# A change to a kernel

A Trainium2 kernel in raw Bass. Each change is traced through the code before it is run; then its result is given, and at the end why.

## The inputs

From the reference program:

~~~python
D_MODEL = 1024
BATCH = 1
SEQ = 256
DEPTH = 2
CHUNK = 64
N_A_LAYERS = DEPTH // 2
N_B_LAYERS = DEPTH - N_A_LAYERS
M_HEADS = 4
M_QK_DIM = D_MODEL // (2 * M_HEADS)
M_V_DIM = D_MODEL // M_HEADS
M_QK_WIDTH = M_HEADS * M_QK_DIM
M_V_WIDTH = M_HEADS * M_V_DIM
M_IN_WIDTH = 2 * M_QK_WIDTH + 2 * M_V_WIDTH + 2 * M_HEADS
GATE_SOFTCAP = 15.0
MH_NORM_EPS = 1e-6
A_HEADS = 16
A_KV_HEADS = 4
A_HEAD_DIM = D_MODEL // A_HEADS
A_GROUP = A_HEADS // A_KV_HEADS
A_KV_WIDTH = A_KV_HEADS * A_HEAD_DIM
WINDOW = 128
WINDOW_CHUNKS = WINDOW // CHUNK
ROPE_THETA = 10000.0
N_EXPERTS = 16
N_GROUPS = 4
EXPERTS_PER_GROUP = N_EXPERTS // N_GROUPS
TOP_K = 2
D_FF_EXPERT = D_MODEL // 2
DN_ALPHA = (2.0 * DEPTH) ** 0.25
DN_BETA = (8.0 * DEPTH) ** -0.25
LN_EPS = 1e-5
kernel_name = 'yoco_mlstm_swa_sink_grouped_moe_deepnorm'
~~~

The reference program's inputs, by name, type and shape:

~~~text
x: float32 [1, 256, 1024]
w_in_a: float32 [1, 1024, 3080]
b_gates_a: float32 [1, 8]
mh_norm_a: float32 [1, 1024]
w_out_a: float32 [1, 1024, 1024]
w_kv_shared: float32 [1024, 512]
w_q_b: float32 [1, 1024, 1024]
sinks_b: float32 [1, 16]
w_out_b: float32 [1, 1024, 1024]
w_router: float32 [1024, 16]
b_router: float32 [16]
w_gu: float32 [2, 16, 1024, 1024]
w_down: float32 [2, 16, 512, 1024]
ln_g: float32 [2, 2, 1024]
ln_b: float32 [2, 2, 1024]
~~~

## The kernel

This version passes the check below. Parts that the changes do not touch are left out, as marked.

~~~python
import concourse.bass as bass
from concourse import mybir
from contextlib import ExitStack
F32 = mybir.dt.float32
I32 = mybir.dt.int32
BF16 = mybir.dt.bfloat16
ACT = mybir.ActivationFunctionType
ALU = mybir.AluOpType
AX_X = mybir.AxisListType.X
SEQ, D = 256, 1024
P = 128
NT = SEQ // P
KC = D // P
HALF = 512
M_HEADS, M_V = 4, 256
M_QK = 128
QK_W, V_W = M_HEADS * M_QK, M_HEADS * M_V
A_HEADS, A_KV, DH, CHUNK = 16, 4, 64, 64
PAIRS = A_HEADS // 2
KV_W = A_KV * DH
EXPERTS, GROUPS, FF = 16, 4, 512
# ... lines 22 to 24 left out
BLOCK = 32
GW = 32 + M_HEADS
START = 2
ROUND_OPS = 6
QUADS = EXPERTS // 4
# ... lines 30 to 32 left out
TOP = 2
LN_EPS, MH_EPS = 1e-5, 1e-6
LOW = -1.0e30
TAKEN = 2.0e30
RING = 22
U_QK, U_V, U_O, U_WO = 0, 4, 8, 12
U_MOE = [16, 122]
U_KV, U_Q, U_WOB = 112, 114, 118
# ... lines 41 to 44 left out
def build(nc, x, w_in_a, b_gates_a, mh_norm_a, w_out_a, w_kv_shared, w_q_b, sinks_b, w_out_b,
          w_router, b_router, w_gu, w_down, ln_g, ln_b, rope, out):
    ctx = ExitStack()
    with ctx:
        def sb(name, shape, dt=F32):
            return ctx.enter_context(nc.sbuf_tensor(name, shape, dt))
        def sem(name):
            return ctx.enter_context(nc.semaphore(name))
        ring = [sb(f"ring{n}", [P, 2, D]) for n in range(RING)]
        ident = sb("ident", [P, P])
        tri = sb("tri", [P, P])
        misc = sb("misc", [P, 8])
        ones, token_no, b_gate, extra_f = misc[:, 0:1], misc[:, 1:2], misc[0:GW, 2:3], misc[:, 4:8]
        rank16 = sb("rank16", [P, EXPERTS])
        rank4 = rank16[:, EXPERTS - GROUPS:EXPERTS]
# ... lines 60 to 63 left out
        hT = sb("hT", [P, KC, SEQ])
        bufA = sb("bufA", [P, 2048])
        bufB = sb("bufB", [P, 2048])
        bufC = sb("bufC", [P, 1536])
        v_shift = sb("v_shift", [P, NT, KV_W])
        w_rt = sb("w_rt", [P, KC, EXPERTS])
        b_rt = sb("b_rt", [P, EXPERTS])
        sink = sb("sink", [P, A_HEADS // 2])
        cs = sb("cs", [P, NT, DH])
        st = sb("st", [P, 160])
# ... lines 74 to 92 left out
        pick = [bufC[:, n * 256:(n + 1) * 256].rearrange("p (t e s) -> p t e s", t=NT, e=4) for n in range(2)]
# ... lines 94 to 102 left out
        r_logit = bufC[:, 1376:1408]
        r_prob = bufC[:, 1408:1440].rearrange("p (t e) -> p t e", t=NT)
        r_sums = bufC[:, 1440:1472].rearrange("p (n e) -> p n e", n=2)
        w_norm = [v_shift[:, 1, 128:256].rearrange("p (k e) -> p k e", k=KC), w_rt]
        norm_col = sb("norm_col", [P, 2, 2, KC])
        w_sum = sb("w_sum", [P, 2, 2, EXPERTS])
        r_sel = st[:, 64:96].rearrange("p (t e) -> p t e", t=NT)
        r_a = st[:, 96:128].rearrange("p (t e) -> p t e", t=NT)
        r_s = st[:, 128:160]
        ro = bufC[:, 1280:1376].rearrange("p (a n) -> p a n", a=3)
        r_low = ro[:, 0, :].rearrange("p (t e) -> p t e", t=NT)
        r_cut = ro[:, 1, :].rearrange("p (t e) -> p t e", t=NT)
        oh = ro[:, 2, :].rearrange("p (t e) -> p t e", t=NT)
        top8 = sb("top8", [P, NT, 8])
        seek = sb("seek", [P, NT, 8])
        pos = sb("pos", [P, EXPERTS, NT])
        lane_no = sb("lane_no", [P, P])
        block_no = sb("block_no", [P, EXPERTS])
        gate = sb("gate", [P, EXPERTS, NT])
        extra = sb("extra", [P, 2], I32)
        ln = st[:, 0:40].rearrange("p (t n) -> p t n", t=NT)
# ... lines 124 to 129 stand in the diff
        ring_in = [sem(f"ring_in{n}") for n in range(RING)]
        freed = sem("freed")
        x_in = [[sem(f"x_in{j}{t}") for t in range(NT)] for j in range(2)]
        gates_w_in, params_in = sem("gates_w_in"), sem("params_in")
        rows_in, rows_part, rows_ready = sem("rows_in"), sem("rows_part"), sem("rows_ready")
        gate_zero = sem("gate_zero")
        consts, counted = sem("consts"), sem("counted")
        cols_in, router_ready, summed, x_dve, sums_done = (
            sem("cols_in"), sem("router_ready"), sem("summed"), sem("x_dve"), sem("sums_done"))
        turned = sem("turned")
        hT_dve, hT_act = sem("hT_dve"), sem("hT_act")
        qk_sb = sem("qk_sb")
        gates_done, gates_read = sem("gates_done"), sem("gates_read")
        v_done, v_sb = sem("v_done"), sem("v_sb")
# ... lines 144 to 151 left out
        mix_done = sem("mix_done")
        ln_rows, ln_std_in, ln_std, ln_ready = sem("ln_rows"), sem("ln_std_in"), sem("ln_std"), sem("ln_ready")
# ... lines 154 to 159 stand in the diff
        heT_sb, back_sb = sem("heT_sb"), sem("back_sb")
        mh_used, num_sb, std_ready, rms_in, rms_std, gated = (
# ... lines 162 to 165 left out
        ov = [{n: sem(f"ov{l}_{n}") for n in ("w_in", "w_used", "pick", "x", "xs", "gu", "silu", "he", "t",
# ... lines 167 to 174 left out
        dch, ach = sem("dch"), sem("ach")
        stored = sem("stored")
        block = ctx.enter_context(nc.Block())
        def slot(i):
            return ring[i % RING], ring_in[i % RING]
# ... lines 180 to 186 stand in the diff
        def _(sp):
            def free_slot(i):
# ... lines 189 to 272 left out
        def _(pool):
# ... lines 274 to 306 left out
            for hd in range(M_HEADS):
                pool.wait_ge(w_exp, hd + 1)
                for blk in range(2):
                    d = wts[:, hd, 256 * blk:256 * blk + P]
                    nc.gpsimd.tensor_tensor(d, d, tri[:, :], ALU.mult).then_inc(w_masked, 1)
# ... lines 312 to 318 left out
        def _(pe):
            mm = nc.tensor.matmul
# ... lines 321 to 330 left out
            def stay_awake(bank, n):
                for _ in range(n):
                    mm(pb[bank][:, :], ident[:, :], ident[:, 0:1].to_broadcast([P, HALF]), start=True, stop=True)
            def turn_sum(l, t, j):
                pe.wait_ge(summed, 4 * l + 2 * t + j + 1)
# ... lines 336 to 346 stand in the diff
                    turn(h, n, t, j, bank0)
            def wait_hT(n, t):
                pe.wait_ge(hT_act, 3 * n + t + 2)
                if t:
                    pe.wait_ge(hT_dve, n + 1)
            def project(i0, t, c, bank, done, between={}, frees=False):
                for k in range(KC):
                    if k in between:
                        between[k]()
                    if t == 0 and c == 0 and k % 2 == 0:
                        need(i0 + k // 2)
                    last = mm(pb[bank][:, :], hT[:, k, t * P:(t + 1) * P],
                              slot(i0 + k // 2)[0][:, k % 2, c * HALF:(c + 1) * HALF], start=k == 0, stop=k == KC - 1)
                    if frees and k == 0:
                        last.then_inc(freed, 1)
                    if t == 1 and c == 1 and k in (1, 3, 5):
                        last.then_inc(freed, 1)
                last.then_inc(done, 1)
# ... lines 365 to 367 left out
            def ln_bcast(l, which, g0, b0):
                r = 2 * l + which
                for c in range(2):
                    bcast_row(g0 + c, r, c)
# ... lines 372 to 387 stand in the diff
            for j in range(2):
                for t in range(NT):
                    pe.wait_ge(x_in[j][t], 16)
                    turn(h, 0, t, j, 4)
            for k in range(KC):
                if k % 2 == 0:
                    need(U_QK + k // 2)
                if k % 4 == 0:
                    pe.wait_ge(hT_act, 1 + k // 2)
                    pe.wait_ge(hT_dve, 1)
# ... lines 398 to 463 left out
            for c in range(2):
                project(U_WO, 0, c, c, mix_done, frees=c == 0)
            pe.wait_ge(gated, 2)
            for j in range(2):
# ... lines 468 to 511 stand in the diff
                            last = nc.tensor.transpose(to, rows_of(h, t, k), table)
                        else:
                            last = mm(to, rows_of(h, t, k), table, start=True, stop=True)
                    last.then_inc(x_got, 1)
                def gate_up(u):
                    m, g = u // 4, u % 4
                    pe.wait_ge(he_ready, E0 + u)
                    for k in range(KC):
# ... lines 520 to 522 left out
                            need(u_gu(l, u) + k // 2)
                        if g == 0 and k % 4 == 0:
# ... lines 525 to 532 stand in the diff
                                      slot(u_gu(l, u) + k // 2)[0][:, k % 2, :]
                                      .rearrange("p (a c n) -> p c a n", a=2, c=2)[:, c],
                                      start=k == 0, stop=k == KC - 1)
                        if k % 2:
                            last.then_inc(freed, 1)
                def turn_table(m):
                    pe.wait_ge(pickg_ready, Q0 + (m + 1))
                    if m < QUADS - 1:
                        pe.wait_ge(x_sb, x_before(l, m + 1) + 4)
# ... lines 542 to 545 left out
                def down(u):
                    pe.wait_ge(heT_sb, E0 + (u + 1))
                    for t in range(NT):
                        pe.wait_ge(y_sb[t], (E0 + u) * 2 - START)
# ... lines 550 to 564 left out
                def scatter(m):
                    pe.wait_ge(back_sb, Q0 + (m + 1))
                    for t in range(NT):
                        pe.wait_ge(y_sb[t], (E0 + 4 * m) * 2 + (8 - START))
                        for c in range(2):
                            ins = mm(pb[4 + 2 * t + c][:, :], back[:, t * P:(t + 1) * P],
                                     ye[t][:, c * HALF:(c + 1) * HALF], start=False, stop=m == QUADS - 1,
# ... lines 572 to 580 stand in the diff
                    u, more = 4 * m, m + 1 < QUADS
# ... lines 582 to 694 left out
            def score(t):
                pe.wait_ge(qT_sb, 4 * t + 4)
                for (tt, par, jj) in SC_ORDER:
# ... lines 698 to 700 left out
                    for gg in range(2):
                        for ci in range(2):
                            g, c = 2 * jj + gg, 2 * t + ci
                            lo = max(0, c - 1) * CHUNK
                            hi = (c + 1) * CHUNK
# ... lines 706 to 746 left out
            project(U_WOB, 0, 0, 0, mix_done, {4: second_scores})
            project(U_WOB, 0, 1, 1, mix_done, {2: lambda: turn_probs(4), 4: lambda: attend(4),
                                            6: lambda: turn_probs(6)})
# ... lines 750 to 757 stand in the diff
            A = nc.scalar.activation
            n_ach = [0]
            def link(ins):
                n_ach[0] += 1
                ins.then_inc(ach, 1)
                act.wait_ge(ach, n_ach[0])
            for first in (x_sb, silu_done):
                act.sem_inc(first, START)
# ... lines 766 to 774 left out
            def take_hT(n, t, bank0):
                for j in range(t, 2):
                    act.wait_ge(turned, 4 * n + 2 * t + j + 1)
                    A(hT[:, 4 * j:4 * j + 4, t * P:(t + 1) * P],
                      pb[bank0 + 2 * t + j][:, :].rearrange("p (k n) -> p k n", k=4), ACT.Copy).then_inc(hT_act, 1)
            def ln_std_part(n, t):
                act.wait_ge(ln_std_in, NT * n + t + 1)
                A(ln[:, t, 15:16], ln[:, t, 14:15], ACT.Sqrt).then_inc(ln_std, 1)
# ... lines 783 to 802 left out
            for g in range(8):
                act.wait_ge(freed, U_V)
                A(qkT[:, g, :], pb[g // 2][:, (g % 2) * SEQ:(g % 2 + 1) * SEQ], ACT.Copy,
                  scale=1.0 if g < 4 else float(M_QK) ** -0.5).then_inc(qk_sb, 1)
# ... lines 807 to 813 left out
            for n, bank in enumerate((5, 6, 7, 4)):
                act.wait_ge(v_done, n + 1)
                A(val[:, n // 2, (n % 2) * HALF:(n % 2 + 1) * HALF], pb[bank][:, :], ACT.Copy).then_inc(v_sb, 1)
            act.wait_ge(d2a, 2)
            A(st[:, 8:16], st[:, 8:16], ACT.Exp).then_inc(a2d, 1)
            for hd in range(M_HEADS):
                act.wait_ge(w_arg, 2 * hd + 2)
                A(wts[:, hd, :], wts[:, hd, :], ACT.Exp).then_inc(w_exp, 1)
            def o_gate(n, bank):
                act.wait_ge(o_done, n + 1)
                A(gate_o[:, n // 2, (n % 2) * HALF:(n % 2 + 1) * HALF], pb[bank][:, :], ACT.Sigmoid).then_inc(o_sb, 1)
# ... lines 825 to 828 left out
            for hd in range(M_HEADS):
                act.wait_ge(num_done, hd + 1)
                for t in range(NT):
                    c = t * M_HEADS + hd
                    A(wts[:, hd, t * P:t * P + M_V], pb[hd][:, t * M_V:(t + 1) * M_V], ACT.Square,
                      scale=st[:, 16 + c:17 + c], accum_out=st[:, 24 + c:25 + c]).then_inc(sq_done, 1)
                    act.wait_ge(sq_done, hd * 2 + t + 1)
            act.wait_ge(rms_in, 1)
            A(st[:, 32:40], st[:, 32:40], ACT.Sqrt).then_inc(rms_std, 1)
            act.wait_ge(std_ready, 1)
            for t in range(NT):
                for hd in range(M_HEADS):
                    c = 40 + t * M_HEADS + hd
                    A(val[:, t, hd * M_V:(hd + 1) * M_V], pb[hd][:, t * M_V:(t + 1) * M_V], ACT.Copy,
                      scale=st[:, c:c + 1]).then_inc(num_sb, 1)
            o_gate(2, 5)
# ... lines 845 to 864 stand in the diff
                    g = u % 4
                    act.wait_ge(freed, u_dn(l, u) + 2)
                    for t in range(NT):
                        A(ye[t][g * BLOCK:(g + 1) * BLOCK, HALF:2 * HALF],
                          pb[2][64 + t * BLOCK:64 + (t + 1) * BLOCK, :], ACT.Copy).then_inc(y_sb[t], 1)
# ... lines 870 to 877 stand in the diff
                        A(ln_row[n][:, c * HALF:(c + 1) * HALF], pb[bank][:, :], ACT.Copy).then_inc(rows_sb, 1)
# ... lines 879 to 881 left out
                for m in range(QUADS):
# ... lines 883 to 924 left out
            for t in range(NT):
# ... lines 926 to 929 left out
                A(v_shift[64:128, t, :], pb[4 + t][0:64, KV_W:2 * KV_W], ACT.Copy).then_inc(v_split, 1)
            for b in range(2):
                act.wait_ge(kT_done, b + 1)
                A(kT[:, 2 * b:2 * b + 2, :].rearrange("p g n -> p (g n)"), pb[4 + b][:, :], ACT.Copy).then_inc(kT_sb, 1)
# ... lines 934 to 940 left out
            def exps(n):
# ... lines 942 to 947 left out
                for s in range(4):
                    A(prob[n % 2][:, s * P:(s + 1) * P], pb[b][:, s * P:(s + 1) * P], ACT.Exp,
                      bias=st[:, o + 4 + s:o + 5 + s], scale=float(DH) ** -0.5, accum_out=st[:, o + 12 + s:o + 13 + s]
                      ).then_inc(e_done, 1)
                A(st[:, o + 8:o + 12], st[:, o + 8:o + 12], ACT.Exp).then_inc(e_done, 1)
            take_qT(0)
            for n in range(4):
                exps(n)
# ... lines 956 to 965 stand in the diff
            V = nc.vector
            n_dch = [0]
            def link(ins):
                n_dch[0] += 1
                ins.then_inc(dch, 1)
                dve.wait_ge(dch, n_dch[0])
            def take_hT(n, t, bank0):
                if t == 0:
                    return
                dve.wait_ge(turned, 4 * n + 2 * t + 1)
                V.tensor_copy(hT[:, 0:4, t * P:(t + 1) * P], pb[bank0 + 2 * t][:, :].rearrange("p (k n) -> p k n", k=4)
                              ).then_inc(hT_dve, 1)
# ... lines 978 to 980 left out
            def fold_norm(l):
# ... lines 982 to 987 left out
                V.tensor_reduce(w_sum[:, l, 0, :], by_k(w), AX_X, ALU.add).then_inc(router_ready, 1)
            def ln_half(n, t, c, src, bank0):
                dve.wait_ge(mix_done, 4 * n + 2 * t + c + 1)
                cc = slice(c * HALF, (c + 1) * HALF)
                V.scalar_tensor_tensor(out=src[:, t, cc], in0=h[:, t, cc], scalar=ALPHA,
                                       in1=pb[bank0 + 2 * t + c][:, :], op0=ALU.mult, op1=ALU.add).then_inc(summed, 1)
                dve.wait_ge(summed, 2 * n + 2 * t + c + 1)
                link(V.bn_stats(ln[:, t, 6 * c:6 * c + 6], src[:, t, cc]))
            def ln_apply(t, c, src, b_banks):
# ... lines 997 to 1009 stand in the diff
            def ln_tile(n, t, src, g_banks, b_banks, turns=0, whole=True):
                link(V.bn_aggr(ln[:, t, 12:14], ln[:, t, 0:12]))
                V.tensor_scalar(ln[:, t, 14:15], ln[:, t, 13:14], LN_EPS, None, ALU.add).then_inc(ln_std_in, 1)
# ... lines 1013 to 1024 left out
            for first in (pick_ready, pickg_ready, he_ready, heT_sb, back_sb, y_sb[0], y_sb[1]):
                dve.sem_inc(first, START)
            V.memset(seek[:, :, :], LOW)
            dve.wait_ge(turned, 2)
            V.tensor_copy(hT[:, 0:4, P:2 * P], pb[6][:, :].rearrange("p (k n) -> p k n", k=4)).then_inc(hT_dve, 1)
# ... lines 1030 to 1037 left out
            V.tensor_tensor(lane[5], lane[1], lane[2], ALU.subtract).then_inc(lanes_ready, 1)
# ... lines 1039 to 1044 left out
            for hd in range(M_HEADS):
                mb = pb[5 + hd // 2][:, (hd % 2) * SEQ:(hd % 2 + 1) * SEQ]
                V.tensor_scalar(wts[:, hd, 0:SEQ], mb, st[:, hd:hd + 1], 0.0, ALU.add, ALU.min).then_inc(w_arg, 1)
# ... lines 1048 to 1054 left out
            dve.wait_ge(cols_in, 16 * 4)
# ... lines 1056 to 1062 left out
            V.reciprocal(st[:, 16:24], st[:, 40:48]).then_inc(den_inv, 1)
            dve.wait_ge(sq_done, 8)
            V.tensor_scalar(st[:, 32:40], st[:, 24:32], 1.0 / M_V, MH_EPS, ALU.mult, ALU.add).then_inc(rms_in, 1)
            dve.wait_ge(rms_std, 1)
            link(V.reciprocal(st[:, 40:48], st[:, 32:40]))
            V.tensor_tensor(st[:, 40:48], st[:, 40:48], st[:, 16:24], ALU.mult).then_inc(std_ready, 1)
            dve.wait_ge(mh_bcast, 1)
            for t in range(NT):
                for c, bank in ((0, 7), (1, 4)):
# ... lines 1072 to 1074 left out
                    link(V.tensor_tensor(gate_o[:, t, cc], gate_o[:, t, cc], pb[bank][:, :], ALU.mult))
                    ins = V.tensor_tensor(val[:, t, cc], val[:, t, cc], gate_o[:, t, cc], ALU.mult)
# ... lines 1077 to 1139 stand in the diff
                link(V.tensor_tensor(r_sel, oh, r_prob, ALU.mult))
                link(V.reduce_sum(r_s[:, 0:2], r_sel, AX_X))
# ... lines 1142 to 1148 stand in the diff
                link(V.tensor_scalar(extra_f[:, 1:2], extra_f[:, 0:1], float(BLOCK), None, ALU.is_gt))
                for r in range(2, P // BLOCK):
                    link(V.tensor_scalar(extra_f[:, 2:3], extra_f[:, 0:1], float(r * BLOCK), None, ALU.is_gt))
                    link(V.tensor_tensor(extra_f[:, 1:2], extra_f[:, 1:2], extra_f[:, 2:3], ALU.add))
                V.tensor_copy(extra[:, l:l + 1], extra_f[:, 1:2]).then_inc(lists, 1)
# ... lines 1154 to 1156 left out
            def make_dest():
# ... lines 1158 to 1169 left out
                for g in range(1, GROUPS):
                    link(V.scalar_tensor_tensor(out=d_step, in0=d_free, scalar=float(g * BLOCK), in1=total[:, :, :, g],
                                                op0=ALU.is_ge, op1=ALU.mult))
                    link(V.tensor_tensor(d_free, d_free, d_step, ALU.add))
                link(V.tensor_reduce(d_sum, by_expert(st[:, 96:128]), AX_X, ALU.add))
                link(V.scalar_tensor_tensor(out=d_step, in0=d_sum, scalar=1.0, in1=d_free, op0=ALU.subtract, op1=ALU.mult))
                link(V.tensor_tensor(dest[:, :, :], d_in, d_step, ALU.subtract))
            def make_perm(m):
# ... lines 1178 to 1187 stand in the diff
                for c in range(2):
                    for t in range(NT):
                        for jh in range(2):
                            q_in, q_out = 32 * (2 * c + t), 32 * (2 * c + jh)
                            last = V.transpose(heT[to][q_out:q_out + 32, :].rearrange("p (k s) -> p k s", k=FC)[:, :, t * BLOCK:(t + 1) * BLOCK],
                                               act_g[n][q_in:q_in + 32, jh * P:(jh + 1) * P].rearrange("p (a k) -> p k a", k=FC))
                return last
            def experts(l):
                Q0, E0 = QUADS * l + START, EXPERTS * l + START
# ... lines 1197 to 1199 left out
                def take_table(m):
                    dve.wait_ge(table_done, QUADS * l + m + 1)
                    V.tensor_copy(back, pb[3][:, 0:2 * P]).then_inc(back_sb, 1)
                def turn_inner(u):
                    dve.wait_ge(he_ready, E0 + (u + 1))
                    turn_blocks(u % 2, u == EXPERTS - 1).then_inc(heT_sb, 1)
                def take_y(u):
                    g = u % 4
                    dve.wait_ge(freed, u_dn(l, u) + 2)
# ... lines 1209 to 1221 stand in the diff
                make_dest()
                dve.wait_ge(lists, l + 1)
# ... lines 1224 to 1226 left out
                for m in range(QUADS):
                    u, more = 4 * m, m + 1 < QUADS
                    if m == 0:
                        dve.wait_ge(pick_ready, Q0 + 1)
                    make_pickg(m).then_inc(pickg_ready, 1)
                    if more:
                        make_perm(m + 1).then_inc(pick_ready, 1)
# ... lines 1234 to 1276 left out
            def overflow(l, rounds):
                s = ov[l]
                with dve.If(rounds > 0):
                    dve.wait_ge(mix_done, 4 * (2 * l + 1) + 4)
                    with dve.Fori(0, rounds) as j:
                        done = j * (EXPERTS + ROUND_OPS)
                        V.tensor_scalar(pos[:, :, :], pos[:, :, :], float(BLOCK), None, ALU.subtract).then_inc(s["dve"], 1)
# ... lines 1284 to 1289 left out
                        V.tensor_scalar(near[:, :, :], near[:, :, :], 1.0, 1.0e6, ALU.subtract, ALU.mult).then_inc(s["dve"], 1)
                        dve.wait_ge(s["dve"], done + 4)
                        V.tensor_tensor(near[:, :, :], near[:, :, :], pos[:, :, :], ALU.add).then_inc(s["dve"], 1)
                        dve.wait_ge(s["dve"], done + 5)
                        V.tensor_scalar(near[:, :, 1], near[:, :, 1], float(BLOCK), None, ALU.add).then_inc(s["dve"], 1)
                        with dve.Fori(0, EXPERTS) as e:
# ... lines 1296 to 1299 left out
                            make_pickg1(e).then_inc(s["pick"], 1)
# ... lines 1301 to 1306 left out
                            dve.wait_ge(s["w_used"], n * (KC + FC) + (KC + FC + START))
                            V.tensor_copy(ye1[0:64, 0:HALF], pb[2][0:64, :])
                            V.tensor_copy(ye1[0:64, HALF:2 * HALF], pb[2][64:128, :]).then_inc(s["ys"], 1)
                    dve.wait_ge(s["z"], rounds * EXPERTS + START)
# ... lines 1311 to 1317 stand in the diff
                for t in range(NT):
                    moe_norm(2 * l + 1, t)
            moe(0)
            for t in range(NT):
                take_hT(3, t, 4)
# ... lines 1323 to 1411 left out
~~~

## The check

Each version is built for the chip and then run in the instruction-level simulator with its race detector on. The run must end, and the outputs must be finite and agree with the reference within bounds. A version can fail by a data race, a semaphore race, a deadlock, NaN or inf, wrong values, a read of memory that it has not written, or a refusal by the build. The simulator fills memory that was never written with NaN and refuses most reads of bytes that still belong to an earlier tile.

## Change 1, to the kernel above

~~~diff
--- before.py
+++ after.py
@@ -124,6 +124,7 @@
         count = st[:, 0:64]
         d_free, d_sum, d_step, d_in = [st[:, 64 + 8 * n:72 + 8 * n].rearrange("p (m t) -> p m t", t=NT) for n in range(4)]
         d_old = st[:, 128:160]
+        raw = [bufC[:, 1472 + 32 * n:1504 + 32 * n] for n in range(NT)]
         near = st[:, 64:96].rearrange("p (e t) -> p e t", t=NT)
         dest = sb("dest", [P, QUADS, NT])
         pb = [ctx.enter_context(nc.psum_tensor(f"pb{n}", [P, HALF], F32)) for n in range(8)]
@@ -154,6 +155,7 @@
         logits, rt_exp_in, rt_exp, chosen, placed, lists = (
             sem("logits"), sem("rt_exp_in"), sem("rt_exp"), sem("chosen"), sem("placed"), sem("lists"))
         pick_ready, pickg_ready = sem("pick_ready"), sem("pickg_ready")
+        pick_early = sem("pick_early")
         x_got, x_sb = sem("x_got"), sem("x_sb")
         table_done = sem("table_done")
         silu_done, he_ready = sem("silu_done"), sem("he_ready")
@@ -180,7 +182,7 @@
         def landed(i):
             return 16 * (i // RING + 1)
         def x_before(l, m):
-            return START + 14 * l + (4 * m - 2 if m else 0)
+            return START + 15 * l + (4 * m - 1 if m else 0)
         SCB = [[[0, 1], [4, 5]], [[2, 3], [6, 7]]]
         SC_ORDER = [(t, par, jj) for t in range(NT) for jj in range(2) for par in range(2)]
         @block.sync
@@ -336,11 +338,15 @@
                 turn(h, 2 + 2 * l, t, j, 0)
             def route_rows(l, t, ks):
                 for k in ks:
-                    last = mm(pb[0][:, t * EXPERTS:(t + 1) * EXPERTS], hT[:, k, t * P:(t + 1) * P], w_norm[l][:, k, :],
+                    last = mm(pb[1 + t][:, 0:EXPERTS], hT[:, k, t * P:(t + 1) * P], w_norm[l][:, k, :],
                               start=k == 0, stop=k == KC - 1)
-                    if t == 0 and k == 0:
+                    if t and k == 0:
                         last.then_inc(freed, 1)
                 return last
+            def place(l, t):
+                pe.wait_ge(chosen, 2 * l + t + 1)
+                mm(pb[1 + t][:, 16:32], tri[:, :], oh[:, t, :], start=True, stop=True)
+                mm(pb[1 + t][:, 32:48], ones[:, 0:1].to_broadcast([P, P]), oh[:, t, :], start=True, stop=True).then_inc(placed, 1)
             def turn_h(n, ln_no, t, bank0):
                 for j in range(2):
                     pe.wait_ge(ln_ready, 2 * (NT * ln_no + t) + j + 1)
@@ -372,16 +378,16 @@
                     last = bcast_row(b0 + c, 4 + r, c)
                 last.then_inc(ln_rows, 1)
             def before_moe(l):
-                def first_tile():
+                def first_turns():
                     for j in range(2):
                         turn_sum(l, 0, j)
-                def sums():
-                    turn_sum(l, 1, 0)
+                def first_rows():
                     pe.wait_ge(router_ready, l + 1)
                     wait_hT(2 + 2 * l, 0)
-                    mm(pb[0][:, 32:64], ones[:, 0:1].to_broadcast([P, P]), w_sum[:, l, :, :].rearrange("p n e -> p (n e)"),
+                    mm(pb[1][:, 64:96], ones[:, 0:1].to_broadcast([P, P]), w_sum[:, l, :, :].rearrange("p n e -> p (n e)"),
                        start=True, stop=True).then_inc(sums_done, 1)
-                return {1: first_tile, 6: sums}
+                    route_rows(l, 0, range(KC)).then_inc(logits, 1)
+                return {2: first_turns, 5: first_rows}, {5: lambda: place(l, 0), 7: lambda: turn_sum(l, 1, 0)}
             for first in (x_got, ov[0]["w_used"], ov[1]["w_used"], ov[0]["z"], ov[1]["z"]):
                 pe.sem_inc(first, START)
             pe.wait_ge(consts, NCONST)
@@ -468,44 +474,27 @@
                 turn(val, 1, 1, j, 0)
             ln_bcast(0, 0, 4, 6)
             wait_hT(1, 1)
-            project(U_WO, 1, 0, 2, mix_done)
-            project(U_WO, 1, 1, 3, mix_done, before_moe(0))
+            early, late = before_moe(0)
+            project(U_WO, 1, 0, 2, mix_done, early)
+            project(U_WO, 1, 1, 3, mix_done, late)
             def moe(l):
-                pe.wait_ge(hT_dve, 3 + 2 * l)
-                route_rows(l, 0, range(0, 4))
-                turn_sum(l, 1, 1)
-                route_rows(l, 0, range(4, KC))
-                route_rows(l, 1, range(0, 4))
-                wait_hT(2 + 2 * l, 1)
-                route_rows(l, 1, range(4, KC)).then_inc(logits, 1)
                 def seed(t, c):
                     pe.wait_ge(ln_ready, 2 * (2 * NT * l + t) + c + 1)
                     mm(pb[4 + 2 * t + c][:, :], alpha_i[:, :], h[:, t, c * HALF:(c + 1) * HALF],
                        start=True, stop=False, skip_group_check=True)
-                stay_awake(1, 2)
-                pe.wait_ge(ln_ready, 2 * (2 * NT * l + 1) + 1)
-                for c in range(2):
-                    seed(0, c)
-                stay_awake(1, 2)
-                pe.wait_ge(chosen, l + 1)
-                for t in range(NT):
-                    mm(pb[1][:, t * 16:(t + 1) * 16], tri[:, :], oh[:, t, :], start=True, stop=True)
-                mm(pb[1][:, 32:64], ones[:, 0:1].to_broadcast([P, P]), ro[:, 2, :], start=True, stop=True).then_inc(placed, 1)
-                pe.wait_ge(ln_ready, 2 * (2 * NT * l + 1) + 2)
-                seed(1, 0)
                 Q0, E0 = QUADS * l + START, EXPERTS * l + START
                 def gather(m, f, bank):
                     half, t = f // 2, f % 2
-                    if f == 0:
+                    if m == 0 and f == 0:
+                        pe.wait_ge(pick_early, l + 1)
+                    elif f == (0 if m else 1):
                         pe.wait_ge(pick_ready, Q0 + (m + 1))
                     if m and f == 1:
                         pe.wait_ge(back_sb, Q0 + m - 1)
                     if m:
                         pe.wait_ge(x_sb, x_before(l, m) + 2 * half)
-                    elif f == 2:
+                    elif f == 3:
                         pe.wait_ge(counted, l + 1)
-                    elif f == 3:
-                        pe.wait_ge(x_sb, x_before(l, 0) + 1)
                     for k in range(4 * half, 4 * half + 4):
                         to, table = pb[bank][:, (k % 4) * P:(k % 4 + 1) * P], pick[m % 2][:, t, :, :].rearrange("p e s -> p (e s)")
                         if m:
@@ -525,8 +514,9 @@
                             if m:
                                 pe.wait_ge(x_sb, x_before(l, m) + 2 * (k // 4 + 1))
                             else:
-                                pe.wait_ge(x_sb, x_before(l, 0) + (k // 4 + 1))
-                                pe.wait_ge(x_dve, 2 * l + (k // 4 + 1))
+                                pe.wait_ge(x_sb, x_before(l, 0) + 3)
+                                if k:
+                                    pe.wait_ge(x_dve, l + 1)
                         for c in range(2):
                             last = mm(pb[0][c * 64:(c + 1) * 64, :].rearrange("p (a n) -> p a n", a=2),
                                       xe[m % 2][:, k, g * SLOTS:(g + 1) * SLOTS],
@@ -572,9 +562,23 @@
                                      skip_group_check=True)
                             if m == QUADS - 1:
                                 ins.then_inc(mix_done, 1)
+                gather(0, 0, 0)
+                turn_sum(l, 1, 1)
+                gather(0, 2, 1)
+                pe.wait_ge(hT_dve, 3 + 2 * l)
+                route_rows(l, 1, range(0, 4))
+                wait_hT(2 + 2 * l, 1)
+                route_rows(l, 1, range(4, KC)).then_inc(logits, 1)
+                stay_awake(3, 2)
+                pe.wait_ge(ln_ready, 2 * (2 * NT * l + 1) + 1)
+                for c in range(2):
+                    seed(0, c)
                 stay_awake(3, 1)
-                for f, bank in enumerate((3, 2, 1, 3)):
-                    gather(0, f, bank)
+                place(l, 1)
+                pe.wait_ge(ln_ready, 2 * (2 * NT * l + 1) + 2)
+                seed(1, 0)
+                gather(0, 1, 3)
+                gather(0, 3, 2)
                 gate_up(0)
                 seed(1, 1)
                 for m in range(QUADS):
@@ -750,8 +754,9 @@
             attend(6)
             ln_bcast(1, 0, 4, 6)
             pe.wait_ge(outT_sb, 4)
-            project(U_WOB, 1, 0, 2, mix_done)
-            project(U_WOB, 1, 1, 3, mix_done, before_moe(1))
+            early, late = before_moe(1)
+            project(U_WOB, 1, 0, 2, mix_done, early)
+            project(U_WOB, 1, 1, 3, mix_done, late)
             moe(1)
         @block.scalar
         def _(act):
@@ -845,20 +850,15 @@
             take_hT(1, 0, 0)
             o_gate(3, 6)
             take_hT(1, 1, 0)
-            take_hT(2, 0, 0)
-            ln_std_part(0, 0)
-            take_hT(2, 1, 0)
-            ln_std_part(0, 1)
             def moe(l):
-                A(extra_f[:, 3:4], ones[:, 0:1], ACT.Exp)
-                act.wait_ge(rt_exp_in, l + 1)
-                for t in range(NT):
-                    A(r_prob[:, t, :], r_logit[:, t * EXPERTS:(t + 1) * EXPERTS], ACT.Exp, bias=r_s[:, t:t + 1], scale=-1.0,
-                      accum_out=r_s[:, 2 + t:3 + t]).then_inc(rt_exp, 1)
+                def exps_of(t):
+                    act.wait_ge(rt_exp_in, 2 * l + t + 1)
+                    A(r_prob[:, t, :], r_logit[:, 0:EXPERTS], ACT.Exp, bias=r_s[:, 0:1], scale=-1.0,
+                      accum_out=r_s[:, 2:3]).then_inc(rt_exp, 1)
                 Q0, E0 = QUADS * l + START, EXPERTS * l + START
                 def take_x(m, f, bank=1):
                     half, t = f // 2, f % 2
-                    act.wait_ge(x_got, (Q0 + m) * 4 + f + 1 - 3 * START)
+                    act.wait_ge(x_got, (Q0 + m) * 4 + (f if m else (0, 2, 1)[f]) + 1 - 3 * START)
                     A(xe[m % 2][:, 4 * half:4 * half + 4, :].rearrange("p k (e t s) -> p k e t s", e=4, t=NT)[:, :, :, t, :],
                       pb[bank][:, :].rearrange("p (k e s) -> p k e s", k=4, e=4), ACT.Copy).then_inc(x_sb, 1)
                 def take_y(u):
@@ -870,8 +870,18 @@
                 def silu(u):
                     act.wait_ge(freed, u_gu(l, u) + 4)
                     A(act_g[u % 2], pb[0][:, 0:256], ACT.Silu).then_inc(silu_done, 1)
-                take_x(0, 0, 3)
+                take_hT(2 + 2 * l, 0, 0)
+                ln_std_part(2 * l, 0)
+                A(misc[:, 3:4], ones[:, 0:1], ACT.Exp)
+                exps_of(0)
+                A(misc[:, 3:4], ones[:, 0:1], ACT.Sqrt)
+                take_x(0, 0, 0)
+                take_hT(2 + 2 * l, 1, 0)
+                ln_std_part(2 * l, 1)
+                A(misc[:, 3:4], ones[:, 0:1], ACT.Exp)
                 take_x(0, 2, 1)
+                exps_of(1)
+                take_x(0, 1, 3)
                 def take_row(n):
                     act.wait_ge(rows_done, 2 * l + n + 1)
                     for c, bank in ((0, 1), (1, 3)):
@@ -956,10 +966,6 @@
             take_qT(1)
             for n in range(4, 8):
                 exps(n)
-            take_hT(4, 0, 0)
-            ln_std_part(2, 0)
-            take_hT(4, 1, 0)
-            ln_std_part(2, 1)
             moe(1)
         @block.vector
         def _(dve):
@@ -997,13 +1003,69 @@
                 cc = slice(c * HALF, (c + 1) * HALF)
                 V.scalar_tensor_tensor(out=h[:, t, cc], in0=src[:, t, cc], scalar=ln[:, t, 16:17],
                                        in1=pb[b_banks[c]][:, :], op0=ALU.mult, op1=ALU.add).then_inc(ln_ready, 1)
+            def route(l, t):
+                mean, rstd, shift = ln[:, t, 12:13], ln[:, t, 16:17], r_cut[:, t, :]
+                nl, hi = r_logit[:, 0:EXPERTS], r_logit[:, 0:8].rearrange("p (q a) -> p q a", a=2)
+                link(V.tensor_scalar(shift, r_sums[:, 0, :], mean, rstd, ALU.mult, ALU.mult))
+                V.tensor_scalar(ln[:, t, 17:18], rstd, -1.0, None, ALU.mult)
+                link(V.tensor_tensor(shift, shift, r_sums[:, 1, :], ALU.subtract))
+                dve.wait_ge(logits, 2 * l + t + 1)
+                link(V.scalar_tensor_tensor(out=nl, in0=pb[1 + t][:, 0:EXPERTS], scalar=ln[:, t, 17:18], in1=shift,
+                                            op0=ALU.mult, op1=ALU.add))
+                V.tensor_reduce(r_s[:, 0:1], nl, AX_X, ALU.min).then_inc(rt_exp_in, 1)
+                if t:
+                    ln_apply(1, 0, h, (6, 7))
+                dve.wait_ge(rt_exp, 2 * l + t + 1)
+                link(V.reciprocal(r_s[:, 4:5], r_s[:, 2:3]))
+                link(V.scalar_tensor_tensor(out=r_sel[:, t, :], in0=r_prob[:, t, :], scalar=r_s[:, 4:5], in1=b_rt[:, :],
+                                            op0=ALU.mult, op1=ALU.add))
+                s4 = r_sel[:, t, :].rearrange("p (q a b) -> p q a b", a=2, b=2)
+                sums = r_s[:, 8:20].rearrange("p (q a) -> p q a", a=3)
+                V.tensor_tensor(sums[:, :, 0:2], s4[:, :, :, 0], s4[:, :, :, 1], ALU.add)
+                link(V.tensor_tensor(hi, s4[:, :, :, 0], s4[:, :, :, 1], ALU.max))
+                link(V.tensor_tensor(sums[:, :, 2], hi[:, :, 0], hi[:, :, 1], ALU.add))
+                gs, key = r_logit[:, 16:20], r_logit[:, 24:28]
+                link(V.reduce_max(gs.rearrange("p (q o) -> p q o", o=1), sums, AX_X))
+                link(V.reduce_max(r_s[:, 0:1], gs, AX_X))
+                link(V.scalar_tensor_tensor(out=key, in0=gs, scalar=r_s[:, 0:1], in1=rank4, op0=ALU.is_equal, op1=ALU.mult))
+                link(V.reduce_max(r_s[:, 2:3], key, AX_X))
+                pen, inside = r_s[:, 8:12], r_s[:, 20:24]
+                V.tensor_scalar(inside, key, r_s[:, 2:3], None, ALU.is_equal)
+                link(V.tensor_scalar(pen, key, r_s[:, 2:3], 1.0, ALU.is_equal, ALU.subtract))
+                q4 = lambda ap: ap.rearrange("p (q a) -> p q a", a=4)
+                b4 = lambda ap: ap.rearrange("p (q o) -> p q o", o=1).to_broadcast([P, 4, 4])
+                link(V.scalar_tensor_tensor(out=q4(r_low[:, t, :]), in0=b4(pen), scalar=-LOW, in1=q4(r_sel[:, t, :]),
+                                            op0=ALU.mult, op1=ALU.add))
+                link(V.max(top8[:, t, :], r_low[:, t, :]))
+                link(V.tensor_copy(seek[:, t, 0:TOP], top8[:, t, 0:TOP]))
+                link(V.match_replace(r_cut[:, t, :], seek[:, t, :], r_low[:, t, :], TAKEN))
+                V.scalar_tensor_tensor(out=q4(oh[:, t, :]), in0=q4(r_cut[:, t, :]), scalar=TAKEN, in1=b4(inside),
+                                       op0=ALU.is_equal, op1=ALU.mult).then_inc(chosen, 1)
+                if t:
+                    ln_apply(1, 1, h, (6, 7))
+            def places(l, t):
+                dve.wait_ge(placed, 2 * l + t + 1)
+                if t == 0:
+                    V.tensor_copy(raw[t], pb[1 + t][:, 16:48])
+                link(V.tensor_tensor(r_a[:, t, :], pb[1 + t][:, 16:32], oh[:, t, :], ALU.mult))
+                if t == 0:
+                    make_pick(t).then_inc(pick_early, 1)
+                else:
+                    make_pick(t).then_inc(pick_ready, 1)
+                    V.tensor_copy(raw[t], pb[1 + t][:, 16:48]).then_inc(counted, 1)
+            def make_pick(t):
+                counted = r_a[:, t, :].rearrange("p (g i) -> p i g", i=QUADS)[:, 0].rearrange("p (g o) -> p g o", o=1)
+                return V.tensor_tensor(pick[0][:, t, :, :], lane_no[:, 1:BLOCK + 1].rearrange("p (e s) -> p e s", e=1)
+                                       .to_broadcast([P, 4, BLOCK]), counted.to_broadcast([P, 4, BLOCK]), ALU.is_equal)
             def mixer_norm(l):
                 n, turns = 2 * l, 4 * (2 + 2 * l)
                 ln_sum(n, 0, h, 0)
                 ln_tile(n, 0, h, (4, 5), (6, 7), turns + 2)
+                dve.wait_ge(sums_done, l + 1)
+                link(V.tensor_copy(bufC[:, 1440:1472], pb[1][:, 64:96]))
+                route(l, 0)
                 ln_half(n, 1, 0, h, 0)
-                dve.wait_ge(sums_done, l + 1)
-                V.tensor_copy(bufC[:, 1440:1472], pb[0][:, 32:64])
+                places(l, 0)
                 take_hT(2 + 2 * l, 1, 0)
                 ln_half(n, 1, 1, h, 0)
                 ln_tile(n, 1, h, (4, 5), (6, 7), turns + 4, False)
@@ -1077,63 +1139,6 @@
                 ins.then_inc(gated, 1)
                 take_hT(1, t, 0)
             mixer_norm(0)
-            def route(l):
-                def b3(ap, n):
-                    return ap.rearrange("p (t o) -> p t o", o=1).to_broadcast([P, NT, n])
-                dve.wait_ge(logits, l + 1)
-                for t in range(NT):
-                    nl = r_logit[:, t * EXPERTS:(t + 1) * EXPERTS]
-                    link(V.scalar_tensor_tensor(out=nl, in0=r_sums[:, 0, :], scalar=ln[:, t, 12:13],
-                                                in1=pb[0][:, t * EXPERTS:(t + 1) * EXPERTS], op0=ALU.mult, op1=ALU.subtract))
-                    last = V.scalar_tensor_tensor(out=nl, in0=nl, scalar=ln[:, t, 16:17], in1=r_sums[:, 1, :],
-                                                  op0=ALU.mult, op1=ALU.subtract)
-                link(last)
-                V.tensor_reduce(r_s[:, 0:2], r_logit.rearrange("p (t e) -> p t e", t=NT), AX_X, ALU.min
-                                ).then_inc(rt_exp_in, 1)
-                ln_apply(1, 0, h, (6, 7))
-                dve.wait_ge(rt_exp, NT * (l + 1))
-                link(V.reciprocal(r_s[:, 4:6], r_s[:, 2:4]))
-                for t in range(NT):
-                    last = V.scalar_tensor_tensor(out=r_sel[:, t, :], in0=r_prob[:, t, :], scalar=r_s[:, 4 + t:5 + t],
-                                                  in1=b_rt[:, :], op0=ALU.mult, op1=ALU.add)
-                link(last)
-                s4 = st[:, 64:96].rearrange("p (q a b) -> p q a b", a=2, b=2)
-                hi = r_logit[:, 0:16].rearrange("p (q a) -> p q a", a=2)
-                sums = r_s[:, 8:32].rearrange("p (q a) -> p q a", a=3)
-                V.tensor_tensor(sums[:, :, 0:2], s4[:, :, :, 0], s4[:, :, :, 1], ALU.add)
-                link(V.tensor_tensor(hi, s4[:, :, :, 0], s4[:, :, :, 1], ALU.max))
-                link(V.tensor_tensor(sums[:, :, 2], hi[:, :, 0], hi[:, :, 1], ALU.add))
-                gs = r_logit[:, 16:24].rearrange("p (t g) -> p t g", t=NT)
-                link(V.reduce_max(r_logit[:, 16:24].rearrange("p (q o) -> p q o", o=1), sums, AX_X))
-                key = r_logit[:, 24:32].rearrange("p (t g) -> p t g", t=NT)
-                link(V.reduce_max(r_s[:, 0:2], gs, AX_X))
-                for t in range(NT):
-                    last = V.scalar_tensor_tensor(out=key[:, t, :], in0=gs[:, t, :], scalar=r_s[:, t:t + 1], in1=rank4,
-                                                  op0=ALU.is_equal, op1=ALU.mult)
-                link(last)
-                link(V.reduce_max(r_s[:, 2:4], key, AX_X))
-                pen, inside = r_s[:, 8:16], r_s[:, 16:24]
-                for t in range(NT):
-                    V.tensor_scalar(inside[:, 4 * t:4 * t + 4], key[:, t, :], r_s[:, 2 + t:3 + t], None, ALU.is_equal)
-                    last = V.tensor_scalar(pen[:, 4 * t:4 * t + 4], key[:, t, :], r_s[:, 2 + t:3 + t], 1.0,
-                                           ALU.is_equal, ALU.subtract)
-                link(last)
-                q4 = lambda ap: ap.rearrange("p (q a) -> p q a", a=4)
-                b4 = lambda ap: ap.rearrange("p (q o) -> p q o", o=1).to_broadcast([P, 8, 4])
-                link(V.scalar_tensor_tensor(out=q4(ro[:, 0, :]), in0=b4(pen), scalar=-LOW, in1=q4(st[:, 64:96]),
-                                            op0=ALU.mult, op1=ALU.add))
-                for t in range(NT):
-                    last = V.max(top8[:, t, :], r_low[:, t, :])
-                link(last)
-                link(V.tensor_copy(seek[:, :, 0:TOP], top8[:, :, 0:TOP]))
-                for t in range(NT):
-                    last = V.match_replace(r_cut[:, t, :], seek[:, t, :], r_low[:, t, :], TAKEN)
-                link(last)
-                V.scalar_tensor_tensor(out=q4(ro[:, 2, :]), in0=q4(ro[:, 1, :]), scalar=TAKEN, in1=b4(inside),
-                                       op0=ALU.is_equal, op1=ALU.mult).then_inc(chosen, 1)
-                ln_apply(1, 1, h, (6, 7))
-                dve.wait_ge(placed, l + 1)
-                link(V.tensor_tensor(r_a, pb[1][:, 0:32].rearrange("p (t e) -> p t e", t=NT), oh, ALU.mult))
             def weigh(l):
                 def b3(ap, n):
                     return ap.rearrange("p (t o) -> p t o", o=1).to_broadcast([P, NT, n])
@@ -1142,7 +1147,7 @@
                 link(V.reciprocal(r_s[:, 2:4], r_s[:, 0:2]))
                 link(V.tensor_tensor(gate[:, :, :].rearrange("p e t -> p t e"), r_sel, b3(r_s[:, 2:4], 16), ALU.mult))
             def take_x(l, f, bank):
-                dve.wait_ge(x_got, (QUADS * l + START) * 4 + f + 1 - 3 * START)
+                dve.wait_ge(x_got, (QUADS * l + START) * 4 + 4 - 3 * START)
                 V.tensor_copy(xe[0][:, 4 * (f // 2):4 * (f // 2) + 4, :].rearrange("p k (e t s) -> p k e t s", e=4, t=NT)[:, :, :, f % 2, :],
                               pb[bank][:, :].rearrange("p (k e s) -> p k e s", k=4, e=4)).then_inc(x_dve, 1)
             def count_rounds(l):
@@ -1178,10 +1183,6 @@
                 return V.tensor_tensor(pick[m % 2].rearrange("p t e s -> p t (e s)"),
                                        lane_no[:, :].rearrange("p (t s) -> p t s", t=1).to_broadcast([P, NT, P]),
                                        dest[:, m, :].rearrange("p (t o) -> p t o", o=1).to_broadcast([P, NT, P]), ALU.is_equal)
-            def make_pick(m):
-                counted = r_a.rearrange("p t (g i) -> p i t g", i=QUADS)[:, m].rearrange("p t (g o) -> p t g o", o=1)
-                return V.tensor_tensor(pick[m % 2], lane_no[:, 1:BLOCK + 1].rearrange("p (t e s) -> p t e s", t=1, e=1)
-                                       .to_broadcast([P, NT, 4, BLOCK]), counted.to_broadcast([P, NT, 4, BLOCK]), ALU.is_equal)
             def make_pickg(m):
                 return V.tensor_tensor(pickg, pick[m % 2], of_quad(gate, m), ALU.mult)
             def turn_blocks(n, to):
@@ -1209,13 +1210,15 @@
                     for t in range(NT):
                         V.tensor_copy(ye[t][g * BLOCK:(g + 1) * BLOCK, 0:HALF],
                                       pb[2][t * BLOCK:(t + 1) * BLOCK, :]).then_inc(y_sb[t], 1)
-                make_pick(0).then_inc(pick_ready, 1)
-                V.reduce_max(extra_f[:, 0:1], pb[1][:, 32:64], AX_X)
-                V.tensor_scalar(count, pb[1][:, 0:64], float(BLOCK), None, ALU.min).then_inc(counted, 1)
+                places(l, 1)
+                dve.wait_ge(counted, l + 1)
+                link(V.tensor_tensor(r_low[:, 0, :], raw[0][:, 16:32], raw[1][:, 16:32], ALU.max))
+                V.reduce_max(extra_f[:, 0:1], r_low[:, 0, :], AX_X)
+                V.tensor_scalar(count.rearrange("p (a t e) -> p t a e", a=2, t=NT),
+                                bufC[:, 1472:1536].rearrange("p (t a e) -> p t a e", a=2, t=NT), float(BLOCK), None, ALU.min)
                 link(V.tensor_scalar(pos[:, :, :].rearrange("p e t -> p t e"), r_a, 1.0, None, ALU.subtract))
-                take_x(l, 1, 2)
-                take_x(l, 3, 3)
                 weigh(l)
+                take_x(l, 3, 2)
                 if l == 0:
                     fold_norm(1)
                 count_rounds(l)
@@ -1311,7 +1314,7 @@
                     dve.wait_ge(s["gs"], 4)
                     V.tensor_copy(extra_f[:, 2:3], extra_f[:, 1:2])
             def moe(l):
-                route(l)
+                route(l, 1)
                 rounds = experts(l)
                 overflow(l, rounds)
                 dve.wait_ge(rows_sb, 4 * (l + 1))
~~~

### Trace

1. Inventory, in diff order.
   - New `raw` = bufC 1472:1504 and 1504:1536; new `pick_early`; `x_before` now 15 per layer, offset 4m-1.
   - PE: `route_rows` moves to bank 1+t, and its `freed` increment moves to t=1. New `place(l,t)` writes cols 16:48 of bank 1+t. `before_moe` returns two dicts; the sums go to `pb[1][:, 64:96]` and the t=0 logits follow at once. The opening of `moe` is reordered, and the gathers run f=0,2,1,3 into banks 0,1,3,2.
   - ACT: `exps_of(t)`, dummies on `misc[:, 3:4]`, three `take_x` calls for m=0.
   - DVE: `route(l,t)`, `places(l,t)`, per-t `make_pick`, counts taken from `raw`, one `take_x`.

2. x counts. ACT takes f=0,2,1, so m=0 gives 3 and m=1..3 give 12, 15 in all. `x_before(0,1)` = 2+3 = 5, and `x_before(1,0)` = 17. `gate_up(0)` waits for START+3 and `x_dve >= l+1`, matching one DVE copy per layer. `x_got` starts at 2. At l=0, `take_x(0,0)` waits 3, `(0,2)` waits 4, `(0,1)` waits 5, and the DVE waits 8+4-6 = 6. The PE issue order 0,2,1,3 agrees.

3. `freed`. Project t=1, c=1 gives increments at k=1,3,5, and the fourth slot was freed by the first routing matmul after it. `route_rows(l,0)` now runs inside the c=0 projection, so `if t and k == 0` puts the increment on t=1, after the projection. The count is still one per layer.

4. Cycle? PE `first_rows` needs `hT_act`, which ACT gives after `first_turns`. DVE `route(l,0)` needs `logits` 2l+1, and ACT `exps_of(0)` answers it. PE `place(l,0)` at k=5 gets `chosen` 2l+1. `turn_sum(l,1,0)` needs `ln_half(n,1,0)`, whose `mix_done` came from the bank 2 projection. ACT `take_x(0,0,0)` waits for gather f=0, which needs only `pick_early`. PE `turn_sum(l,1,1)` needs `ln_half(n,1,1)`, after a `take_hT` satisfied by the earlier turn. ACT then reaches `exps_of(1)` after gather f=2. No cycle shows.

5. Routing arithmetic. Old: rstd*(mean*S0 - L) - S1. New: L*(-rstd) + (mean*rstd*S0 - S1). These are equal. `sums` is 4 groups by 3 = 12 columns, r_s 8:20, and `inside` is 20:24, so they do not overlap. `count` is rebuilt as (a,t,e) from raw (t,a,e), the old order tri t0, tri t1, ones t0, ones t1. The max over both `ones` parts equals the old 32-wide maximum. All three free dims are legal.

6. Bank 1 over time, t=0. `turn_sum(l,0,1)` writes it, and ACT reads it in `take_hT`. `wait_hT(2+2l, 0)` precedes the sums, so that read is finished. Then PE issues:
   `mm(pb[1][:, 64:96], ...).then_inc(sums_done, 1)`
   `route_rows(l, 0, range(KC)).then_inc(logits, 1)`
   The latter is eight matmuls into `pb[1][:, 0:16]`, all 128 partitions, with no wait between.
   DVE has `dve.wait_ge(sums_done, l + 1)` then `link(V.tensor_copy(bufC[:, 1440:1472], pb[1][:, 64:96]))`.
   Can that read overlap the eight writes?

7. `sums_done` fires on completion of the sums matmul. From then the DVE may read bank 1 while PE writes bank 1. The DVE's next wait on PE is `logits`, inside `route`, after the copy. PE's next wait on a DVE result that follows the copy is `chosen`, in `place(l,0)`, after the eight matmuls. `router_ready` and `hT_act` are both waited for before the sums. Nothing orders the copy with these matmuls. The bytes are disjoint (cols 64:96 against 0:16), but bank and quadrants are the same. The Trainium skill's PSUM page states that two engines on one bank × quadrant collide even at disjoint columns, giving an error and wrong reads.

8. Did the older form have this? Sums and logits shared bank 0 there, but `moe` began with `pe.wait_ge(hT_dve, 3 + 2 * l)`. The DVE's `take_hT(2 + 2 * l, 1, 0)` follows the copy of `pb[0][:, 32:64]`, so that wait put the read before `route_rows(l, 0, ...)`. The t=0 rows did not otherwise need the t=1 half of hT. The new code keeps the wait only before `route_rows(l, 1, ...)`, which leaves t=0 uncovered. The gap appears in both layers.

9. Other bank uses. `places(l,0)` copies raw[0] and multiplies from bank 1 before `pick_early`, and gather f=2 into bank 1 comes after the f=0 gather's wait on `pick_early`. `route_rows(l,1)` writes bank 2 after `hT_dve`, closing the DVE read. `stay_awake(3, 2)` follows `wait_hT(…, 1)`, so ACT has left bank 3. Gather f=3 into bank 2 waits on `counted`, which is on the raw[1] copy. `gate_up(0)` into bank 0 waits on x_sb. These close.

10. ACT dummies. The added lines write `misc[:, 3:4]` three times per layer. From the first (Exp) to the second (Sqrt), the wait `rt_exp_in` depends on no increment issued after the first. So the same-engine overwrite has no semaphore, while the kernel elsewhere waits on `sq_done` between overlapping Square outputs. ACT is strict FIFO according to the Trainium skill's TensorE page, which does not itself speak of write completion. This is a second, weaker suspicion, of the same class.

11. Early writes in bufC: `raw[0]` at 1472:1504 and `pick[0][:, 0]` are now written during the t=1 projection. Aliases of bufC lie in omitted lines, so nothing is concluded.

12. Weighing. Counts, values and progress agree. The missing order between the DVE read of `pb[1][:, 64:96]` and PE's writes of `pb[1][:, 0:16]` is present on every pass and met first, in layer 0, before the dummy overwrites can matter. The expected failure is a PSUM bank conflict reported as a race; the remaining doubt is whether the detector works by bank for disjoint columns.

Verdict before the run: it fails with a data race (chance of passing: 27 in 100).

### Result

The version failed with a data race.

~~~text
PsumBankConflict: PSUM bank conflict (core 0): DVE READ(pb1) and the earlier PE WRITE(pb1) both use PSUM bank 1, partitions 0-31, and nothing orders them: the earlier instruction is PE instruction #252 and engine DVE is only synchronized with PE instructions through #244.
Prior Instruction I-1119 :  PE Matmult out=[dt.float32@pb1_set:[[512, 128], [1, 16]]] in=[dt.float32@v_shift_set+496:[[512, 128], [1, 16]], dt.float32@hT_set+1792:[[2048, 128], [1, 128]]] start_tensor_calc=False stop_tensor_calc=True tile_size=(128, 128) tile_position=(0, 0)  update:S[logits]++1
Current Instruction I-3895 : DVE TensorCopy wait:S[sums_done]>=1 out=[dt.float32@bufC_set+1440:[[1536, 128], [1, 32]]] in=[dt.float32@pb1_set+64:[[512, 128], [1, 32]]]  update:S[dch]++1
~~~

## Trying a fix

Steps 6 to 8 found it: the DVE TensorCopy from pb1+64 waits only for sums_done, which synchronizes DVE through PE #244, while PE #252 is the last logits matmul into bank 1. Step 10's unordered dummy writes to misc[:, 3:4] are mended alongside.

~~~diff
--- before.py
+++ after.py
@@ -873,7 +873,7 @@
                 take_hT(2 + 2 * l, 0, 0)
                 ln_std_part(2 * l, 0)
-                A(misc[:, 3:4], ones[:, 0:1], ACT.Exp)
+                link(A(misc[:, 3:4], ones[:, 0:1], ACT.Exp))
                 exps_of(0)
-                A(misc[:, 3:4], ones[:, 0:1], ACT.Sqrt)
+                link(A(misc[:, 3:4], ones[:, 0:1], ACT.Sqrt))
                 take_x(0, 0, 0)
                 take_hT(2 + 2 * l, 1, 0)
@@ -1063,4 +1063,5 @@
                 ln_tile(n, 0, h, (4, 5), (6, 7), turns + 2)
                 dve.wait_ge(sums_done, l + 1)
+                dve.wait_ge(logits, 2 * l + 1)
                 link(V.tensor_copy(bufC[:, 1440:1472], pb[1][:, 64:96]))
                 route(l, 0)
~~~

The logits wait puts all eight routing matmuls before the copy, and place(l, 0) writes bank 1 only after chosen, which follows the copy. PE needs nothing from that copy before logits, so no cycle arises. The two links order the dummy writes and change only the ach count, which link itself keeps. The remaining risk is a second fault, likely in bufC aliases on left-out lines, now written earlier by raw and pick. Chance of passing: 73 in 100.

The patched version passed the check.

The run confirms that the patched version passes; it was not run on a chip. The `logits` wait cures the fault and gives up the copy's and the `shift` arithmetic's overlap with the eight matmuls. The older `sums_done` wait is now redundant. "change only the ach count" is false: `link` also makes ACT wait for each of the two writes. Whether those links were needed is not proven. The `bufC` alias remark is a guess at left-out lines.

## Why change 1 failed

The deciding rule is in the message and the Trainium skill's PSUM page: bank and quadrant count, even with disjoint columns. Before the change, `pe.wait_ge(hT_dve, 3 + 2 * l)` protected the read, because `take_hT(2 + 2 * l, 1, 0)` on DVE followed the copy. By that page a real overlap raises `PSUM_COLLISION` and can corrupt the read, so the result on a chip could be wrong (not run).

The trace in hindsight. Steps 6 to 8 decided it, and they hold. The failing result settles the doubt in step 12: the detector does work by bank for disjoint columns. Neither run settles step 10: the first stopped before it could tell, and the patched version already had `link` around the first two dummy writes of each layer. Step 11 rested on left-out lines and concluded nothing; the patched version passes with those early writes in place.

To carry over. When matmuls are moved earlier into a PSUM bank that another engine reads or writes, check which wait, removed or now behind them, had kept that access before them, counting by bank and quadrant rather than by columns.
